# A change to a kernel

A Trainium2 kernel in raw Bass. Each change is traced through the code before it is run; then its result is given, and at the end why.

## The inputs

From the reference program:

~~~python
D_MODEL = 1024
BATCH = 1
SEQ = 512
DEPTH = 2
N_CONV_LAYERS = DEPTH // 2
N_ATTN_LAYERS = DEPTH - N_CONV_LAYERS
N_HEADS = 8
HEAD_DIM = D_MODEL // (2 * N_HEADS)
V_HEAD_DIM = 2 * HEAD_DIM
CONV_WIDTH = 31
FFN_CONV_WIDTH = 3
D_FF = ((8 * D_MODEL // 3 + 255) // 256) * 256
N_BUCKETS = 32
MAX_DISTANCE = 128
MAX_EXACT = N_BUCKETS // 2
Q_BLOCK = 128
EPS = 1e-6
DEPTH_2 = 1
A_HEADS = 8
A_HEAD_DIM = 64
A_WIDTH = A_HEADS * A_HEAD_DIM
IDX_HEADS = 4
IDX_DIM = 64
TOPK_MAX = 256
B_HEADS = 8
B_NOPE_DIM = 64
B_ROPE_DIM = 32
B_QK_DIM = B_NOPE_DIM + B_ROPE_DIM
B_V_DIM = 64
B_WIDTH = B_HEADS * B_V_DIM
Q_LORA = 256
KV_LORA = 128
ROPE_THETA = 10000.0
REL_BUCKETS = 32
REL_MAX_DIST = 128
N_BRANCHES = 2
D_FF_2 = 4 * D_MODEL
NEG_INF = -1e30
IN_SIZES = (A_WIDTH, A_HEAD_DIM, A_HEAD_DIM, IDX_HEADS * IDX_DIM, IDX_DIM, IDX_HEADS,
            Q_LORA, KV_LORA, B_ROPE_DIM, N_BRANCHES * D_MODEL)
D_IN = sum(IN_SIZES)
_drawn_inputs = setup_inputs
def setup_inputs(seed=0):
    out = dict(first_inputs(seed))
    for name, value in second_inputs(seed + 1).items():
        if name != "x":
            out[name + "_2"] = value
    return out
def setup_inputs(seed=0):
    import zlib
    import numpy as np
    out = dict(_drawn_inputs(seed))
    spreads = {}
    factors = {'cm_b1': 4.041,
     'cm_ln_b': 3.046,
     'lam': 3.021,
     'ffn_dwb': 3.052,
     'attn_norm_g_2': 7.311,
     'b_gate_2': 8.0,
     'q_latent_norm_g_2': 8.0,
     'kv_latent_norm_g_2': 8.0,
     'mlp_norm_g_2': 4.028,
     'final_norm_g_2': 2.769}
    for name, (base, spread) in spreads.items():
        noise = np.random.default_rng([zlib.crc32(name.encode()), seed]).standard_normal(out[name].shape)
        drawn = base * np.exp(spread * noise) if base else spread * noise
        out[name] = __import__('jax').numpy.asarray(drawn.astype(out[name].dtype))
    for name, factor in factors.items():
        out[name] = (out[name] * factor).astype(out[name].dtype)
    return out
~~~

## The kernel

This version passes the check below. Parts that the changes do not touch are left out, as marked.

~~~python
import math
from contextlib import ExitStack
import numpy as np
import concourse.bass as bass
from concourse import mybir
# ... lines 6 to 11 stand in the diff
P = 128
S = 512
D = 1024
DT = 8
F1 = 2816
F2 = 4096
H = 8
NB = 32
EPS = 1e-6
BIG = 8e30
CONV = 31
PAD = CONV - 1
LAMBDA_INIT = 0.8 - 0.6 * math.exp(-0.3 * 1)
NSTG = 4
NRAW = 3
NW = 3
AHEAD = 2
# ... lines 29 to 35 stand in the diff
    places, at = {}, 0
    for name, n in order:
        places[name] = at
        at += n // P
    return order, places, at
def thresholds():
    n = np.maximum(np.arange(0, 200), 1).astype(np.float32)
    large = 16 + (np.log(n / np.float32(16)) / np.float32(math.log(8.0)) * np.float32(16)).astype(np.int32)
    bucket = np.where(np.arange(0, 200) < 16, np.arange(0, 200), np.minimum(large, 31))
    return np.array([-1e9] + [float(np.argmax(bucket >= b)) for b in range(1, NB)], np.float32)
def constant_table():
    p = np.arange(P)
    thr = thresholds()[p % NB]
    sc1 = 4 * np.arange(64)[None, :] + (p // NB)[:, None] - P + thr[:, None]
    own = (p[:, None] // NB == np.arange(4)[None, :]).astype(np.float32)
    iq = np.broadcast_to(np.arange(P)[None, :], (P, P))
    f = (10000.0 ** (-np.arange(0, 32, 2, dtype=np.float32) / np.float32(32))).astype(np.float32)
    inv = np.tile(f, 8)
    is_cos = (p // 32 == 2).astype(np.float32)
    a = np.where(p // 32 == 2, -1.0, np.where(p // 16 == 6, -1.0, 1.0))
    b = is_cos * (math.pi / 2)
    return np.concatenate([sc1, thr[:, None], own, iq, inv[:, None], is_cos[:, None], a[:, None], b[:, None]],
                          axis=1).astype(np.float32)
C_SC1, C_THR, C_OWN, C_IQ, C_INV, C_COS, C_A, C_B, C_N = 0, 64, 65, 69, 197, 198, 199, 200, 201
# ... lines 60 to 63 left out
def weight_plan():
    plan = []
    def gemm(name, k0, k1, cols):
        for c in cols:
            for i, n in kparts(k1 - k0):
                plan.append((name, k0 + i, n, c, 256))
# ... lines 70 to 101 left out
def turns():
    for unit in (2048.0, 1.0):
        rest, parts = 2 * math.pi, []
# ... lines 105 to 108 left out
class Queue:
# ... lines 110 to 116 left out
    def do(self, fn, waits=(), signal=True):
# ... lines 118 to 120 left out
        self.items.append((fn, self.sem if signal else None, 1))
        return (self.sem, self.count)
    def dma(self, fn, sem, waits=()):
        self.wait(*waits)
        self.items.append((fn, sem, 16))
# ... lines 126 to 133 left out
class Ring:
    def __init__(self, bufs):
        self.bufs, self.free, self.n = bufs, [() for _ in bufs], 0
    def take(self):
        i = self.n % len(self.bufs)
        self.n += 1
        free, self.free[i] = self.free[i], None
        assert free is not None, "a buffer taken before it was left"
        return i, self.bufs[i], free
def program(nc, ins, out, stop=None):
    _, place, NV = vector_places()
    plan = weight_plan()
    ctx = ExitStack()
    with ctx:
# ... lines 148 to 150 left out
        def sb(shape, dt=F32, where=None):
            names[0] += 1
            return (where or ctx).enter_context(nc.sbuf_tensor(f"t{names[0]}", shape, dt))
        T, V, A, G, SP = (Queue(sem(f"s_{x}")) for x in ("pe", "dve", "act", "pool", "sp"))
        banks = [ctx.enter_context(nc.psum_tensor(f"bank{i}", [P, S], F32)) for i in range(8)]
        def act(out_, in_, func, w=(), bias=0.0, scale=1.0, accum=None):
            if accum is None:
                return A.do(lambda e: e.activation(out_, in_, func, bias=bias, scale=scale), w)
            return A.do(lambda e: e.activation(out_, in_, func, bias=bias, scale=scale, accum_out=accum), w)
        def stt(out_, in0, scalar, in1, op0, op1, w=()):
            return V.do(lambda e: e.scalar_tensor_tensor(out=out_, in0=in0, scalar=scalar, in1=in1, op0=op0, op1=op1), w)
        def tt(out_, in0, in1, op, w=(), q=V):
            return q.do(lambda e: e.tensor_tensor(out_, in0, in1, op), w)
        def ts(out_, in0, s1, s2, op0, op1=None, w=(), q=V):
            if op1 is None:
                return q.do(lambda e: e.tensor_scalar(out_, in0, s1, None, op0), w)
            return q.do(lambda e: e.tensor_scalar(out_, in0, s1, s2, op0, op1), w)
        def copy(out_, in_, w=(), q=V):
            return q.do(lambda e: e.tensor_copy(out_, in_), w)
        def recip(out_, in_, w=()):
            return V.do(lambda e: e.reciprocal(out_, in_), w)
        def ttr(out_, in0, in1, scale, start, op0, op1, accum, w=()):
            return V.do(lambda e: e.tensor_tensor_reduce(out_, in0, in1, scale, start, op0, op1, accum), w)
        def mm(out_, lhsT, rhs, start, stop_, w=(), signal=False):
            return T.do(lambda e: e.matmul(out_, lhsT, rhs, start=start, stop=stop_, skip_group_check=True), w, signal)
        def turn(out_, in_, w=(), signal=False):
            return T.do(lambda e: e.transpose(out_, in_, ident[:, :]), w, signal)
        def mm3(out_, l, r, start, stop_, w=(), signal=False):
            mm(out_, l[0], r[0], start, False, w)
            mm(out_, l[0], r[1], False, False)
            return mm(out_, l[1], r[0], False, stop_, (), signal)
# ... lines 182 to 184 left out
        stg = [sb([P, 1024]) for _ in range(NSTG)]
        whi = [sb([P, 1024], F32R) for _ in range(NW)]
        wlo = [sb([P, 1024], F32R) for _ in range(NW)]
        vec = sb([P, NV])
        cst = sb([P, C_N])
        tab = sb([P, 40 + 256])
        ones = sb([P, P])
        ident = sb([P, P])
        causal = sb([P, S])
# ... lines 194 to 208 stand in the diff
        smalls = [0]
        def cols(n):
            smalls[0] += n
            return small[:, smalls[0] - n:smalls[0]]
        mhalf = cols(4)
        t_ones = V.do(lambda e: e.memset(ones[:, :], 1.0))
        t_half = G.do(lambda e: e.memset(mhalf, -0.5))
        t_id0 = G.do(lambda e: e.memset(ident[:, :], 0.0))
        t_id = G.do(lambda e: e.affine_select(out=ident[:, :], in_=ident[:, :], pattern=[[-1, P]],
# ... lines 218 to 222 left out
        for name, _, n, _, c in plan:
            offs.append(at.get(name, 0))
            at[name] = offs[-1] + P * n * c
        free_stg = [()] * NSTG
        state = {"dma": 0, "split": 0, "next": 0, "used": 0}
        halves, done_w = {}, {}
        def fetch():
# ... lines 230 to 232 left out
            name, _, n, _, c = plan[j]
            src = ins[name][offs[j]:offs[j] + P * n * c].rearrange("(p l) -> p l", p=P)
            dst = stg[j % NSTG][:, 0:n * c]
            SP.dma(lambda e: e.dma_start(dst, src), s_stg[j % NSTG], free_stg[j % NSTG])
# ... lines 237 to 240 left out
        def split(j):
            _, _, n, _, c = plan[j]
            k = state["used"]
            state["used"] += 1
            L = n * c
            src, hi, lo = stg[j % NSTG][:, 0:L], whi[k % NW][:, 0:L], wlo[k % NW][:, 0:L]
            w = [done_w.get(k - NW)]
            a = act(hi, src, ACT.Copy, [arrived(j)] + w)
            v = tt(lo, src, hi.bitcast(F32), ALU.subtract, [a] + w)
            halves[j] = (hi.rearrange("p (k c) -> p k c", c=c), lo.rearrange("p (k c) -> p k c", c=c), (a, v), k)
        def block(name, k0):
            j = state["next"]
            assert plan[j][:2] == (name, k0), (plan[j], name, k0)
            state["next"] += 1
# ... lines 255 to 258 left out
                free_stg[i % NSTG] = (halves[i][2][1],)
                fetch()
            return halves[j]
        mod_plan = [(0, ch, k) for ch in range(6) for k in range(DT)] + [(1, ch, k) for ch in range(6) for k in range(DT)]
        rctx = ExitStack()
        raw = [sb([P, D], F32, rctx) for _ in range(NRAW)]
        s_raw = [sem(f"s_raw{i}") for i in range(NRAW)]
        rstate = {"dma": 0, "next": 0}
        def fetch_raw(w=()):
# ... lines 268 to 274 stand in the diff
            j = rstate["next"]
# ... lines 276 to 281 stand in the diff
        t_x += [None] * 4
        for t in range(4, DT):
            load(XT[:, t, :], ins["xT"].rearrange("(t p) s -> p t s", p=P)[:, t, :], s_in[t])
            t_x[t] = (s_in[t], 32)
            t_x[t - 4] = (s_in[t], 32)
        for _ in range(NSTG):
            fetch()
        t_cst = load(cst[:, :], ins["cst"], s_in[1])
        t_tab = load(tab[:, :], ins["tab"], s_in[2])
# ... lines 291 to 294 left out
            def take(self):
                i = self.ids[self.n % len(self.ids)]
                self.n += 1
                free, self.free[i] = self.free[i], None
                assert free is not None, "a bank taken before it was left"
                return i, banks[i], free
        acc = Banks([0, 1, 2, 3, 4])
        msc = Banks([5])
        nrm = Banks([6])
        spread = Banks([7])
        beside = []
        def aside():
            for g in beside:
                next(g, None)
        def gemm(name, X, k0, k1, evac, groups=1):
            for g in range(groups):
# ... lines 311 to 326 stand in the diff
                for m, (b, bank, tok) in enumerate(tiles):
                    fr = evac(2 * g + m, b, bank, tok)
                    if fr is not None:
                        acc.free[b] = tuple(fr)
                aside()
        def gemm_tok(name, X, width, groups, evac):
            for g in range(groups):
                tiles = [acc.take() for _ in range(2)]
                toks = [None] * 4
                for i, n in kparts(DT):
                    hi, lo, tw, k = block(name, i)
                    for q in range(n):
                        xh, xl, tx = X(i + q)
                        for tb in range(4):
                            c = slice(tb * P, (tb + 1) * P)
                            first, last = i + q == 0, i + q == DT - 1
                            o = 256 * (tb % 2)
                            tok = mm3(tiles[tb // 2][1][:, o:o + width], (xh[:, c], xl[:, c]), (hi[:, q, :], lo[:, q, :]),
                                      first and tb % 2 == 0, last, list(tw) + list(tx) + (list(tiles[tb // 2][2]) if first else []),
                                      last or (q == n - 1 and tb == 3))
                            if last:
                                toks[tb] = tok
                    done_w[k] = tok
                for x, (b, bank, _) in enumerate(tiles):
                    for y in range(2):
                        fr = evac(g, 2 * x + y, bank[:, 256 * y:256 * y + width], [toks[2 * x], toks[2 * x + 1]])
# ... lines 353 to 375 stand in the diff
                nrm.free[self.b] = (t,)
                stat4.free[0] = stat4r.free[0] = ()
                if power:
                    t = tt(r, v, mhalf, ALU.pow, [t, t_half, Sums.read], G)
                    v = r
                i, d, fr = diag.take()
                b, bank, bfr = spread.take()
                for tb in range(4):
                    td = ts(d[:, tb * P:(tb + 1) * P], ident[:, :], v[:, tb:tb + 1], None, ALU.mult, None, [t, t_id] + list(fr))
                    tp = mm(bank[:, tb * P:(tb + 1) * P], ones[:, :], d[:, tb * P:(tb + 1) * P], True, True,
                            [td, t_ones] + list(bfr), tb == 3)
                Sums.read = td
                diag.free[i] = (tp,)
                return b, bank, tp
        Sums.read = None
        stat4, stat4r = Ring([cols(4)]), Ring([cols(4)])
        def norm_of(tiles, toks, count):
            s = Sums(len(tiles))
            for a, t in zip(tiles, toks):
                s.add(a, [t])
            return s.over_partitions(count)
        def split_into(hi, lo, src, w, bias=None, wr=()):
            if bias is None:
                a = act(hi, src, ACT.Copy, list(w) + list(wr))
                v = tt(lo, src, hi.bitcast(F32), ALU.subtract, [a] + list(w) + list(wr))
            else:
                a = act(hi, src, ACT.Identity, list(w) + list(wr), bias=bias)
                v = stt(lo, src, bias, hi.bitcast(F32), ALU.add, ALU.subtract, [a] + list(w) + list(wr))
# ... lines 404 to 406 left out
        tx = list(t_x)
# ... lines 408 to 411 left out
        def make_h(r, gain, bias, gtok, keep=False):
            rb, bank, tr = r
            wr = ((T.sem, T.count),)
            lows = []
            def low():
                t, i, b, ta, tv = lows.pop(0)
# ... lines 418 to 423 left out
            for t in range(DT):
                i, b, fr = tmp.take()
                tv = stt(b[:, :], x_tile(t), gain[:, t:t + 1], bank[:, :], ALU.mult, ALU.mult, [tx[t], tr, gtok] + list(fr))
                if bias is None:
                    ta = act(Hh[:, t, :], b[:, :], ACT.Copy, [tv] + list(wr))
                else:
                    ta = act(Hh[:, t, :], b[:, :], ACT.Identity, [tv] + list(wr), bias=bias[:, t:t + 1])
                lows.append((t, i, b, ta, tv))
# ... lines 432 to 434 left out
            if not keep:
                spread.free[rb] = (tv,)
        def add_to_x(Y, ty, r, gain, gtok):
# ... lines 438 to 440 left out
            def add():
                t, i, b, tv = adds.pop(0)
                tx[t] = tt(x_tile(t), x_tile(t), b[:, :], ALU.add, [tv, tx[t]])
                tmp.free[i] = (tx[t],)
                s.add(x_tile(t), [tx[t]])
            for t in range(DT):
                i, b, fr = tmp.take()
                tv = stt(b[:, :], Y[:, t, :], gain[:, t:t + 1], bank[:, :], ALU.mult, ALU.mult, [ty[t], tr, gtok] + list(fr))
                adds.append((t, i, b, tv))
                if len(adds) > 1:
                    add()
            add()
            spread.free[rb] = (tv,)
            return s
        class Squared:
            def __init__(self, Y, ty):
                self.s, self.Y, self.ty, self.late = Sums(DT), Y, ty, []
            def add(self, m):
# ... lines 459 to 501 stand in the diff
        def scaled_gain(l, ch, g):
            o = gain_cols()
            return o, stt(o, modv[:, 48 * l + 8 * ch:48 * l + 8 * ch + 8], 1.0, vcol("norm_g", 32 * l + 8 * g, 8),
                          ALU.add, ALU.mult, [tmod[l, ch], t_vec])
        def gated_gain(l, ch, g):
            o = gain_cols()
            return o, tt(o, modv[:, 48 * l + 8 * ch:48 * l + 8 * ch + 8], vcol("norm_g", 32 * l + 8 * g, 8),
                         ALU.mult, [tmod[l, ch], t_vec])
        def shift(l, ch):
            return modv[:, 48 * l + 8 * ch:48 * l + 8 * ch + 8]
        def store(t):
            dst, src = out.rearrange("(t p) s -> p t s", p=P)[:, t, :], x_tile(t)
            SP.dma(lambda e: e.dma_start(dst, src), s_out, [tx[t]])
# ... lines 515 to 518 left out
        def play():
            blk = ctx.enter_context(nc.Block())
            blk.sync(SP.play)
            blk.tensor(T.play)
# ... lines 523 to 525 left out
        def settle():
            return tuple((q.sem, q.count) for q in (T, V, A, G))
        with ExitStack() as ph:
            s = Sums(DT)
            for t in range(DT):
                s.add(x_tile(t), [tx[t]])
            all_of(modulation([(0, 0), (0, 1)]))
            g, tg = scaled_gain(0, 1, 0)
            U = sb([P, DT, PAD + S], F32, ph)
# ... lines 535 to 582 left out
            order = list(range(DT - N_CONV_PE))
# ... lines 584 to 601 left out
            Y = U[:, :, PAD:]
            ty = [None] * DT
# ... lines 604 to 619 left out
        def ffn_phase(l, xs, end, also=None):
            with ExitStack() as ph:
                HIDh = sb([P, FIRST_HALF, S], F32R, ph)
                HIDl = sb([P, FIRST_HALF, S], F32R, ph)
                Y = sb([P, DT, S], F32, ph)
# ... lines 625 to 630 left out
                ty = [None] * DT
                ysq = None
                hid_read = end
                for part, (a, b) in enumerate(FFN_CHUNKS):
                    hid = [None] * (b - a)
                    for j in range(a // 2, b // 2):
                        parts = {}
                        def evac(m, bk, bank, tok, j=j, parts=parts, a=a, hid=hid):
                            ch = 2 * j + m % 2
# ... lines 640 to 645 left out
                            t2 = stt(o[:, 2:S], bank[:, 0:S - 2], vec[:, w3 + c:w3 + c + 1], o[:, 2:S],
# ... lines 647 to 667 left out
                    hid_read = ((T.sem, T.count),)
# ... lines 669 to 680 left out
        class Core:
# ... lines 682 to 687 left out
            def scores(self, it):
                N = it["N"]
# ... lines 690 to 693 left out
            def soft(self, it):
                N = it["N"]
                it["P"] = []
                for b, bank, t0 in it["S"]:
# ... lines 698 to 702 left out
                    t2 = act(p[:, 0:N], p[:, 0:N], ACT.Exp, [t1], bias=m, scale=-1.0, accum=z)
                    it["P"].append((i, p, z, t2))
            def weigh(self, it):
                N = it["N"]
                i, p, z, t = it["P"][0]
                r = self.col()
                if len(it["P"]) == 1:
                    t1 = recip(r, z, [t])
                    tp = ts(p[:, 0:N], p[:, 0:N], r, None, ALU.mult, None, [t1])
                else:
                    i2, p2, z2, t2 = it["P"][1]
# ... lines 714 to 718 left out
                    tp = stt(p[:, 0:N], p[:, 0:N], r, p2[:, 0:N], ALU.mult, ALU.add, [t1, t5])
                    self.pr.free[i2] = (tp,)
                it["W"] = (i, p, tp)
            def turned(self, it):
                N = it["N"]
                i, p, tp = it["W"]
# ... lines 725 to 732 left out
            def values(self, it):
                k, a, tc = it["aT"]
                dst, w = it["dest"]()
                nk = it["N"] // P
                for kb in range(nk):
                    v, tv = it["v"](kb)
                    tok = mm(dst, v, a[:, kb * P:(kb + 1) * P], kb == 0, kb == nk - 1, [tc, tv] + list(w), kb == nk - 1)
                self.aT.free[k] = (tok,)
                it["done"](tok)
            def run(self, items):
                flow, done = [], 0
                for it in items:
                    flow.append(it)
                    self.step(flow, len(flow) - 1)
                    yield
                for x in range(4):
                    self.step(flow, len(flow) + x)
                    yield
# ... lines 751 to 755 left out
                if at(i - 2):
                    self.turned(at(i - 2))
                if at(i):
                    self.soft(at(i))
                if at(i - 1):
                    self.weigh(at(i - 1))
                if at(i - 3):
                    self.values(at(i - 3))
        def bias_tables(tb, tm_, dst, ngroups, qcols, scol, waits, w_dst):
# ... lines 765 to 779 stand in the diff
                t2 = act(dst[:, :, 64 * m:64 * m + 64], src, ACT.Copy, [t1] + list(w_dst))
                msc.free[b] = (t2,)
                yield t2
# ... lines 783 to 792 stand in the diff
            Vt = sb([P, 4, D], F32, ph)
            Bm = sb([P, H, S], F32, ph)
            aT = Ring([sb([P, S], F32, ph) for _ in range(2)])
            pr = Ring([sb([P, S], F32, ph) for _ in range(4)])
            stat = sb([P, 8 * 4 * 7], F32, ph)
            lamw = sb([P, 64], F32, ph)
            lc = sb([P, 8], F32, ph)
            for x in range(4):
                pr.free[x] = end
            aT.free[0] = aT.free[1] = end
            r = xs.over_partitions(D)
            make_h(r, vcol("kv_norm_g", 0, 8), None, t_vec, keep=True)
            g, tg = scaled_gain(1, 1, 0)
            lv = tab[:, 40:40 + 256]
            t0 = ttr(lamw[:, :], lv[:, 0:64], lv[:, 64:128], 1.0, 0.0, ALU.mult, ALU.add, lc[:, 0:1], [t_tab] + list(end))
            t1 = ttr(lamw[:, :], lv[:, 128:192], lv[:, 192:256], 1.0, 0.0, ALU.mult, ALU.add, lc[:, 1:2], [t0])
            t2 = act(lc[:, 2:4], lc[:, 0:2], ACT.Exp, [t1])
            t3 = tt(lc[:, 4:5], lc[:, 3:4], lc[:, 2:3], ALU.subtract, [t2])
            t_lam = ts(lc[:, 5:6], lc[:, 4:5], -LAMBDA_INIT, None, ALU.add, None, [t3])
            t_sub = ts(lc[:, 6:7], vcol("subln_g"), 1.0 - LAMBDA_INIT, None, ALU.mult, None, [t_vec, t3])
            Tb, t_tb = table(0, ph, end)
# ... lines 814 to 820 stand in the diff
                for h in range(H):
                    t0 = ts(Bm[:, h, 0:256], causal[:, 0:256], tab[:, 32 + h:33 + h], 8.0, ALU.add, ALU.mult, [t_causal, t_tab] + list(end))
                    t1 = tt(Bm[:, h, 384:512], Bm[:, h, 384:512], causal[:, 384:512], ALU.add, [t0, last])
                    t_bias[h] = (t0, t1)
                    yield
            tk, tq, t_v = [None] * DT, [None] * DT, [None] * 4
            tables = biases()
            beside[:] = [tables]
            def evac(m, b, bank, tok):
# ... lines 830 to 832 left out
            def evac_v(g, tb, cols_, toks):
                t_v[tb] = act(Vt[:, tb, 256 * g:256 * g + 256], cols_, ACT.Copy, toks + list(end))
                return t_v[tb]
# ... lines 836 to 843 left out
            h_read = ((T.sem, T.count),)
# ... lines 845 to 847 left out
            def diff_item(h, qb):
                N = P * (qb + 1)
                def dest():
                    if qb == 0:
                        cur[h] = obanks.take()
                    _, bank, fr = cur[h]
                    return bank[:, qb * P:(qb + 1) * P], (fr if qb == 0 else ())
                def done(tok):
                    if qb < 3:
                        return
                    b, bank, _ = cur[h]
# ... lines 859 to 881 left out
            Y, ty = Kt, [None] * DT
            ysq = Squared(Y, ty)
            k_read = ((T.sem, T.count),)
# ... lines 885 to 902 left out
        with ExitStack() as ph:
            GT = sb([P, 16, S], F32, ph)
            Msel = sb([P, 1280], F32, ph)
            AK = sb([P, S], F32, ph)
# ... lines 907 to 912 left out
            with ExitStack() as pm:
                QM = sb([P, 4, S], F32, pm)
                KM = sb([P, 4, S], F32, pm)
# ... lines 916 to 921 left out
                IQ, IK, CQ = QM[:, 0:2, :], QM[:, 2, :], VB
# ... lines 923 to 941 left out
                def rotate(dst, bank, tok, w):
# ... lines 943 to 946 left out
                    t2 = tt(dst[64:96, :], b[64:96, :], b3[64:96, :], ALU.add, [t0, t1] + list(w))
# ... lines 948 to 950 left out
                def evac(m, b, bank, tok):
                    if m == 7:
                        t1, t2 = rotate(KM[:, 0, :], bank, [tok], list(end) + [t_pos])
                        for x in range(1, 4):
                            t2 = act(KM[64:96, x, :], KM[64:96, 0, :], ACT.Copy, [t2] + list(end))
                        tz[7] = t2
                        return (t1,)
                    dst = [IQ[:, 0, :], IQ[:, 1, :], IK, AK[:, :], CQ[:, 0, :], CQ[:, 1, :], CQ[:, 2, :]][m]
# ... lines 959 to 969 left out
                def best():
                    t_sel[0] = act(Msel[:, 0:P], causal[:, S - P:S], ACT.Copy, [t_causal] + list(end))
                    ta = None
                    for qb in range(1, 4):
                        N = P * (qb + 1)
# ... lines 975 to 990 left out
                        src = sc
                        for _ in range(16):
# ... lines 993 to 997 left out
                            src = wk
# ... lines 999 to 1030 left out
                t_iread = (T.sem, T.count)
                y_wr = (t_iread,)
                hi, lo, tw, k = block("w_uv", 0)
# ... lines 1034 to 1047 left out
                def mla_heads(j):
                    wr = [t_iread] + list(qk_read.get(j - 2, ()))
                    got = []
                    hi, lo, tw, k = block("w_uq", 0)
                    for x in range(2):
# ... lines 1053 to 1059 left out
                        t1, t2 = rotate(q, bank, [t0], wr)
# ... lines 1061 to 1063 left out
                    hi, lo, tw, k = block("w_uk", 0)
# ... lines 1065 to 1073 left out
                def mla_item(h, qb, toks):
                    N = P * (qb + 1)
                    x = 2 * ((h // 2) % 2) + h % 2
                    def dest():
                        if qb == 0:
                            cur[h] = obanks.take()
                        _, bank, fr = cur[h]
                        return bank[0:64, qb * P:(qb + 1) * P], (fr if qb == 0 else ())
                    def done(tok):
                        if qb < 3:
                            return
                        qk_read[h // 2] = (tok,)
                        b, bank, _ = cur[h]
                        if h % 2 == 0:
                            pend[h // 2] = diag.take()
# ... lines 1089 to 1091 left out
                        if h % 2:
                            tyb[h // 2] = split_into(YBh[:, h // 2, :], YBl[:, h // 2, :], o[:, :], [t0], None, y_wr)
                            diag.free[i] = tyb[h // 2]
                    return {"N": N, "in1": causal[:, S - N:S], "tin1": [t_causal], "scale": 96.0 ** -0.5,
                            "comps": [(QM[0:96, x, qb * P:(qb + 1) * P], KM[0:96, x, 0:N], toks)],
                            "v": lambda kb: (VB[:, kb, 64 * h:64 * h + 64], t_vb), "dest": dest, "done": done}
                def mla_items():
                    made = {0: mla_heads(0)}
                    for j in range(4):
                        for n in range(8):
                            yield mla_item(2 * j + n // 4, n % 4, made[j][n // 4])
                            if n == 4 and j < 3:
                                made[j + 1] = mla_heads(j + 1)
                all_of(core.run(mla_items()))
            end2 = settle()
            with ExitStack() as pa:
                B2 = [sb([P, H, S], F32, pa) for _ in range(2)]
                posq = sb([P, S], F32, pa)
                sc2 = sb([P, P], F32, pa)
# ... lines 1111 to 1120 stand in the diff
                obanks = Banks([6, 7])
                msc = Banks([4, 5])
                tya = [[None] * 4, [None] * 4]
                ready_b, b2_read = {}, {0: [t_sc2], 1: [t_sc2]}
                def biases(qb):
                    N = P * (qb + 1)
# ... lines 1127 to 1133 stand in the diff
                    got = []
                    for h in range(H):
                        got.append(tt(B[:, h, 0:N], B[:, h, 0:N], Msel[:, QOFF[qb]:QOFF[qb] + N], ALU.add, [last, t_sel[qb]]))
                        yield
                    ready_b[qb] = got
                def dsa_item(h, qb, cur):
                    N = P * (qb + 1)
                    rows = slice(64 * (h % 2), 64 * (h % 2) + 64)
                    def dest():
                        if h % 4 == 0:
                            cur[h // 4] = obanks.take()
                        _, bank, fr = cur[h // 4]
                        return bank[0:64, (h % 4) * P:(h % 4 + 1) * P], (fr if h % 4 == 0 else ())
                    def done(tok):
                        if h % 4 < 3:
                            return
                        b, bank, _ = cur[h // 4]
                        i, o, fr = diag.take()
# ... lines 1152 to 1157 left out
                        tya[h // 4][qb] = split_into(YAh[:, c, qb * P:(qb + 1) * P], YAl[:, c, qb * P:(qb + 1) * P],
                                                     ov, [t0, t1], None, y_wr)
                        diag.free[i] = tya[h // 4][qb]
                    return {"N": N, "in1": B2[qb % 2][:, h, 0:N], "tin1": [ready_b[qb][h]], "scale": 0.125,
                            "comps": [(AQ[rows, h // 2, qb * P:(qb + 1) * P], AK[rows, 0:N], [taq[h // 2], tz[3]])],
                            "v": lambda kb: (AV[:, kb, :], t_av), "dest": dest, "done": done}
                def dsa_items():
                    all_of(biases(0))
                    for qb in range(4):
# ... lines 1167 to 1174 left out
                        b2_read[qb % 2] = [(V.sem, V.count)]
                all_of(core.run(dsa_items()))
                msc = Banks([5])
            end2 = settle()
            if stop in ("ya", "yb"):
# ... lines 1180 to 1182 left out
                for t in range(4):
                    dst = out.rearrange("(t p) s -> p t s", p=P)[:, t, :]
# ... lines 1185 to 1216 left out
        with ExitStack() as ph:
# ... lines 1218 to 1221 left out
            for part, (a, b) in enumerate(FF2_CHUNKS):
                hid = [None] * 16
                def evac(m, b, bank, tok, hid=hid, hid_read=hid_read):
                    i, o, fr = tmp.take()
                    t0 = act(o[:, :], bank[:, :], ACT.Relu, [tok] + list(fr))
                    t1 = tt(o[:, :], o[:, :], o[:, :], ALU.mult, [t0])
                    tmp.free[i] = hid[m] = split_into(HIDh[:, m, :], HIDl[:, m, :], o[:, :], [t1], None, hid_read)
                    return (t0,)
                gemm("ff1", HX, 0, DT, evac, 8)
                if part == 1:
                    xsq = Squared(XT, tx)
                def evac_y(m, b, bank, tok, part=part):
                    tx[m] = tt(x_tile(m), x_tile(m), bank[:, :], ALU.add, [tok, tx[m]])
                    if part == 1:
                        xsq.add(m)
                    return (tx[m],)
                gemm("ff2", lambda q: (HIDh[:, q, :], HIDl[:, q, :], hid[q]), a, b, evac_y, 4)
                hid_read = ((T.sem, T.count),)
        _, rb, tr = xsq.s.over_partitions(D)
        for t in range(DT):
            tx[t] = stt(x_tile(t), x_tile(t), vcol("final_norm_g_2", t), rb[:, :], ALU.mult, ALU.mult, [tx[t], tr, t_vec])
            store(t)
        SP.wait((s_out, 16 * DT))
        play()
def pack(w, blocks):
    parts = []
    for _, k, n, c, width in blocks:
        b = w[k * P:(k + n) * P, c:c + width].reshape(n, P, width)
        parts.append(np.ascontiguousarray(b.transpose(1, 0, 2)).reshape(-1))
    return np.concatenate(parts)
def layout(inputs):
    a = {k: np.asarray(v) for k, v in inputs.items()}
# ... lines 1254 to 1259 stand in the diff
    none = np.zeros((1, H), np.float32)
    got["tab"] = np.concatenate(
        [np.tile(r1, (4, 1)), np.tile(np.concatenate([none, r1[:-1]]), (4, 1)),
         np.tile(r2, (4, 1)), np.tile(np.concatenate([none, r2[:-1]]), (4, 1)),
         np.tile(r1[NB - 1:], (P, 1)), np.tile(a["lam"][0].reshape(1, 256), (P, 1))], axis=1)
    got["pos_q"] = np.ascontiguousarray(np.broadcast_to(pos[None, :], (P, S)))
    got["pos_k"] = np.ascontiguousarray(np.repeat(pos.reshape(P, 4).T, NB, axis=0))
    w = {"cm_w1": a["cm_w1"][0], "cm_w2": a["cm_w2"][0], "w_k": a["w_k"], "w_v": a["w_v"], "w_q": a["w_q"][0],
         "w_o": a["w_o"][0]}
# ... lines 1269 to 1272 left out
    cuts = np.cumsum([512, 64, 64, 256, 64, 4, 256, 128, 32])
    aq, ak, av, iq, ik, iw, cq, ckv, kr, gates = np.split(z, cuts, axis=1)
    krs = np.concatenate([kr[:, 16:], kr[:, :16]], axis=1)
    w["z_ch"] = np.concatenate([iq, ik, ik, ak, ak, cq, ckv, ik, kr, krs, aq], axis=1)
    w["z_tok"] = np.concatenate([av, iw], axis=1)
    w["gates"] = gates
    uq = a["w_uq_2"][0].reshape(256, 8, 96)
    w["w_uq"] = np.concatenate([uq, uq[:, :, 80:96], uq[:, :, 64:80]], axis=2).reshape(256, 1024)
    ukv = a["w_ukv_2"][0].reshape(128, 8, 128)
    w["w_uk"] = ukv[:, :, :64].reshape(128, 512)
    w["w_uv"] = ukv[:, :, 64:].reshape(128, 512)
# ... lines 1284 to 1290 stand in the diff
    return got
def kernel(**inputs):
    import concourse.bacc as _bacc
    from concourse.bass_utils import run_bass_kernel_spmd as _run
    arrays = layout(inputs)
    nc = _bacc.Bacc("TRN2", target_bir_lowering=False, num_devices=1)
    ins = {n: nc.dram_tensor(f"in_{n}", v.shape, mybir.dt.from_np(v.dtype), kind="ExternalInput").ap()
           for n, v in arrays.items()}
    out = nc.dram_tensor("out", (D, S), F32, kind="ExternalOutput").ap()
    program(nc, ins, out)
    r = _run(nc, [{f"in_{n}": v for n, v in arrays.items()}], core_ids=[0])
    return np.ascontiguousarray(np.asarray(r.results[0]["out"]).T)[None]
~~~

## The check

Each version is built for the chip and then run in the instruction-level simulator with its race detector on. The run must end, and the outputs must be finite and agree with the reference within bounds. A version can fail by a data race, a semaphore race, a deadlock, NaN or inf, wrong values, a read of memory that it has not written, or a refusal by the build. The simulator fills memory that was never written with NaN and refuses most reads of bytes that still belong to an earlier tile.

## Change 1, to the kernel above

~~~diff
--- before.py
+++ after.py
@@ -6,6 +6,7 @@
 F32 = mybir.dt.float32
 F32R = mybir.dt.float32r
 I32 = mybir.dt.int32
+BF16 = mybir.dt.bfloat16
 ALU = mybir.AluOpType
 ACT = mybir.ActivationFunctionType
 AX = mybir.AxisListType
@@ -29,7 +30,7 @@
 FIRST_HALF = 12
 N_CONV_PE = 2
 def vector_places():
-    order = [("c", D), ("mod_b", 2 * 6 * D), ("norm_g", 2 * 4 * D), ("cm_b1", 2 * D), ("cm_dw", CONV * D),
+    order = [("mod_b", 2 * 6 * D), ("norm_g", 2 * 4 * D), ("cm_b1", 2 * D), ("cm_dw", CONV * D),
              ("cm_dwb", D), ("cm_ln_g", D), ("cm_ln_b", D), ("cm_b2", D), ("kv_norm_g", D), ("subln_g", P),
              ("ffn_dw", 2 * 3 * 2 * F1), ("ffn_dwb", 2 * 2 * F1), ("attn_norm_g_2", D), ("b_gate_2", 2 * D),
              ("q_latent_norm_g_2", 256), ("kv_latent_norm_g_2", P), ("mlp_norm_g_2", D), ("final_norm_g_2", D)]
@@ -194,15 +195,18 @@
         small = sb([P, 64])
         tmp = Ring([sb([P, S]) for _ in range(4)])
         sq = Ring([sb([P, S]) for _ in range(2)])
-        diag = Ring([sb([P, S])])
+        diag = Ring([sb([P, S]) for _ in range(2)])
+        steps = Ring([sb([P, S], BF16) for _ in range(3)])
         gains = sb([P, 8 * 8])
         modv = sb([P, 96])
         s_stg = [sem(f"s_stg{i}") for i in range(NSTG)]
         s_in = [sem(f"s_in{i}") for i in range(8)]
         s_out = sem("s_out")
+        loads = {}
         def load(dst, src, s, w=()):
             SP.dma(lambda e: e.dma_start(dst, src), s, w)
-            return (s, 16)
+            loads[id(s)] = loads.get(id(s), 0) + 16
+            return (s, loads[id(s)])
         t_vec = load(vec[:, :], ins["vec"], s_in[0])
         def vcol(name, i=0, n=1):
             return vec[:, place[name] + i:place[name] + i + n]
@@ -268,7 +272,7 @@
             j = rstate["dma"]
             if j < len(mod_plan):
                 l, ch, k = mod_plan[j]
-                dst, src = raw[j % NRAW][:, :], ins[f"mod_w{l}"][k * P:(k + 1) * P, ch * D:(ch + 1) * D]
+                dst, src = raw[j % NRAW][:, :], ins[f"mod_w{l}"][ch * D + k * P:ch * D + (k + 1) * P, :]
                 SP.dma(lambda e: e.dma_start(dst, src), s_raw[j % NRAW], w)
                 rstate["dma"] += 1
         def raw_block(l, ch, k):
@@ -276,6 +280,8 @@
             assert mod_plan[j] == (l, ch, k) and j < rstate["dma"]
             rstate["next"] += 1
             return raw[j % NRAW], (s_raw[j % NRAW], 16 * (j // NRAW + 1))
+        c_act = sb([P, D], F32, rctx)
+        t_c = load(c_act[:, :], ins["c"], s_in[3])
         for _ in range(NRAW):
             fetch_raw()
         t_x = [load(XT[:, t, :], ins["xT"].rearrange("(t p) s -> p t s", p=P)[:, t, :], s_in[4 + t % 4]) for t in range(4)]
@@ -311,16 +317,18 @@
                 tiles = [acc.take() for _ in range(2)]
                 for i, n in kparts(k1 - k0):
                     hi, lo, tw, k = block(name, k0 + i)
-                    for q in range(n):
+                    ends = i + n == k1 - k0
+                    order = [(q, m) for q in range(n) for m in range(2)]
+                    for q, m in sorted(order, key=lambda x: x[1]) if i + n == k1 - k0 else order:
                         xh, xl, tx = X(i + q)
-                        for m, (_, bank, fr) in enumerate(tiles):
-                            ws = hi[:, q, m * P:(m + 1) * P], lo[:, q, m * P:(m + 1) * P]
-                            first, last = i + q == 0, i + q == k1 - k0 - 1
-                            tok = mm3(bank[:, :], ws, (xh, xl), first, last,
-                                      list(tw) + list(tx) + (list(fr) if first else []),
-                                      last or (q == n - 1 and m == 1))
-                            if last:
-                                tiles[m] = (*tiles[m][:2], tok)
+                        _, bank, fr = tiles[m]
+                        ws = hi[:, q, m * P:(m + 1) * P], lo[:, q, m * P:(m + 1) * P]
+                        first, last = i + q == 0, i + q == k1 - k0 - 1
+                        tok = mm3(bank[:, :], ws, (xh, xl), first, last,
+                                  list(tw) + list(tx) + (list(fr) if first else []),
+                                  last or (q == n - 1 and m == 1))
+                        if last:
+                            tiles[m] = (*tiles[m][:2], tok)
                     done_w[k] = tok
                     if i + n < k1 - k0:
                         aside()
@@ -353,23 +361,40 @@
                     acc.free[b] = (fr,)
         class Sums:
             def __init__(self, n):
-                self.n, self.i = n, 0
+                self.n, self.i, self.begun = n, 0, False
                 self.b, self.bank, self.fr = nrm.take()
-            def add(self, tile, toks, square=True):
+            def add(self, tile, toks, square=True, early=False):
                 if square:
                     i, s, fr = sq.take()
                     t = act(s[:, :], tile, ACT.Square, list(toks) + list(fr))
                     src, w = s, [t]
                 else:
                     t, src, w = None, tile, list(toks)
+                if early:
+                    if self.i == 0:
+                        self.part = diag.take()
+                        t2 = copy(self.part[1][:, :], src[:, :], w + list(self.part[2]))
+                    else:
+                        t2 = tt(self.part[1][:, :], self.part[1][:, :], src[:, :], ALU.add, w + [self.added])
+                    sq.free[i] = (t2,)
+                    self.added = t2
+                    self.i += 1
+                    if early == "last":
+                        tok = self.products(self.part[1], [t2])
+                        diag.free[self.part[0]] = (tok,)
+                    return t
                 self.i += 1
+                tok = self.products(src, w)
+                if square:
+                    sq.free[i] = (tok,)
+                return t
+            def products(self, src, w):
+                first, last = not self.begun, self.i == self.n
+                self.begun = True
                 for tb in range(4):
                     self.tok = mm(self.bank[:, tb:tb + 1], src[:, tb * P:(tb + 1) * P], ones[:, 0:1],
-                                  self.i == 1 and tb == 0, self.i == self.n, [t_ones] + w + (list(self.fr) if self.i == 1 else []),
-                                  tb == 3)
-                if square:
-                    sq.free[i] = (self.tok,)
-                return t
+                                  first and tb == 0, last, [t_ones] + w + (list(self.fr) if first else []), tb == 3)
+                return self.tok
             def over_partitions(self, count, power=True):
                 v, r = stat4.take()[1], stat4r.take()[1]
                 t = ts(v, self.bank[:, 0:4], 1.0 / count, EPS if power else 0.0, ALU.mult, ALU.add, [self.tok])
@@ -459,43 +484,24 @@
                 self.late.append(m)
                 while len(self.late) > 2 or (self.late and m == DT - 1):
                     q = self.late.pop(0)
-                    self.s.add(self.Y[:, q, :], [self.ty[q]])
+                    self.s.add(self.Y[:, q, :], [self.ty[q]], early={5: "last", 6: False, 7: False}.get(q, True))
         gain_n = [0]
         def gain_cols():
             gain_n[0] += 8
             return gains[:, gain_n[0] - 8:gain_n[0]]
-        c_act = cols(8)
-        macc = Ring([sb([P, D], F32, rctx) for _ in range(2)])
-        t_cact = act(c_act, vcol("c", 0, 8), ACT.Silu, [t_vec])
+        t_cact = act(c_act[:, :], c_act[:, :], ACT.Silu, [t_c])
         tmod = {}
         def modulation(chunks):
-            ends = []
-            def finish_chunk(l, ch, i, m, tv):
-                bi, bank, bfr = msc.take()
-                for t in range(DT):
-                    tp = mm(bank[:, t:t + 1], m[:, t * P:(t + 1) * P], ones[:, 0:1], True, True,
-                            [tv, t_ones] + list(bfr), t == DT - 1)
-                macc.free[i] = (tp,)
-                yield
+            for l, ch in chunks:
                 a = 48 * l + 8 * ch
-                tmod[l, ch] = tt(modv[:, a:a + 8], bank[:, 0:8], vcol("mod_b", a, 8), ALU.add, [tp, t_vec])
-                msc.free[bi] = (tmod[l, ch],)
-            for l, ch in chunks:
-                i, m, fr = macc.take()
                 for k in range(DT):
                     wb, tw = raw_block(l, ch, k)
-                    if k == 0:
-                        tv = ts(m[:, :], wb[:, :], c_act[:, 0:1], None, ALU.mult, None, [tw, t_cact] + list(fr))
-                    else:
-                        tv = stt(m[:, :], wb[:, :], c_act[:, k:k + 1], m[:, :], ALU.mult, ALU.add, [tw, tv])
-                    fetch_raw([tv])
-                    if ends and k:
-                        next(ends[0], None)
-                        if k == 3:
-                            ends.pop()
-                    yield
-                ends.append(finish_chunk(l, ch, i, m, tv))
-            yield from ends[0]
+                    t = ttr(wb[:, :], wb[:, :], c_act[:, :], 1.0, 0.0, ALU.mult, ALU.add, modv[:, a + k:a + k + 1], [tw, t_cact])
+                    fetch_raw([t])
+                    if k < DT - 1:
+                        yield
+                tmod[l, ch] = tt(modv[:, a:a + 8], modv[:, a:a + 8], vcol("mod_b", a, 8), ALU.add, [t, t_vec])
+                yield
         def all_of(g):
             for _ in g:
                 pass
@@ -765,15 +771,16 @@
             for m in range(ngroups // 16):
                 b, bank, fr = msc.take()
                 for u in range(4):
-                    i, st, sfr = tmp.take()
+                    i, st, sfr = steps.take()
                     for x in range(4):
                         g = 16 * m + 4 * u + x
                         t0 = ts(st[:, x * P:(x + 1) * P], qcols, scol(g), None, ALU.is_ge, None, list(waits) + list(sfr))
                     for x in range(4):
                         g = 4 * u + x
-                        t1 = mm(bank[:, 32 * g:32 * g + 32], st[:, x * P:(x + 1) * P], tb, True, True,
-                                [t0, tm_] + list(fr), x == 3)
-                    tmp.free[i] = (t1,)
+                        for y in range(3):
+                            t1 = mm(bank[:, 32 * g:32 * g + 32], st[:, x * P:(x + 1) * P], tb[:, y, :], y == 0, y == 2,
+                                    [t0, tm_] + list(fr), x == 3 and y == 2)
+                    steps.free[i] = (t1,)
                     if u < 3:
                         yield None
                 src = bank[:, :].rearrange("p (j h) -> p h j", h=H)
@@ -783,10 +790,15 @@
         def table(at, where, w):
             d = sb([P, H], F32, where)
             t = sb([P, 4 * H], F32, where)
+            parts = sb([P, 3, 4 * H], BF16, where)
             t0 = tt(d[:, :], tab[:, at:at + 8], tab[:, at + 8:at + 16], ALU.subtract, [t_tab] + list(w))
             for i in range(4):
                 t1 = ts(t[:, 8 * i:8 * i + 8], d[:, :], cst[:, C_OWN + i:C_OWN + i + 1], 8.0, ALU.mult, ALU.mult, [t0, t_cst])
-            return t, t1
+            for y in range(3):
+                t1 = copy(parts[:, y, :], t[:, :], [t1])
+                if y < 2:
+                    t1 = tt(t[:, :], t[:, :], parts[:, y, :], ALU.subtract, [t1])
+            return parts, t1
         with ExitStack() as ph:
             Qt = sb([P, DT, S], F32, ph)
             Kt = sb([P, DT, S], F32, ph)
@@ -814,7 +826,7 @@
             t_bias = [None] * H
             def biases():
                 last = None
-                for t0 in bias_tables(Tb[:, :], t_tb, Bm[:, :, 256:512], 64, cst[:, C_IQ:C_IQ + P],
+                for t0 in bias_tables(Tb, t_tb, Bm[:, :, 256:512], 64, cst[:, C_IQ:C_IQ + P],
                                       lambda g: cst[:, C_SC1 + g:C_SC1 + g + 1], [t_cst], end):
                     last = t0
                     yield
@@ -1111,10 +1123,10 @@
                 stat = sb([P, 8 * 4 * 3], F32, pa)
                 posqi = B2[0][:, 0, :].bitcast(I32)
                 poski = B2[0][:, 1, 0:P].bitcast(I32)
-                load(posqi, ins["pos_q"], s_in[3], end2)
-                t_pk = load(poski, ins["pos_k"], s_in[1], end2)
-                t_pq = copy(posq[:, :], posqi, [(s_in[3], 32)] + list(end2))
-                t0 = copy(sc2[:, :], poski, [(s_in[1], 32)] + list(end2))
+                t_pqi = load(posqi, ins["pos_q"], s_in[3], end2)
+                t_pki = load(poski, ins["pos_k"], s_in[1], end2)
+                t_pq = copy(posq[:, :], posqi, [t_pqi] + list(end2))
+                t0 = copy(sc2[:, :], poski, [t_pki] + list(end2))
                 t_sc2 = ts(sc2[:, :], sc2[:, :], cst[:, C_THR:C_THR + 1], None, ALU.add, None, [t0])
                 Tb, t_tb = table(16, pa, end2)
                 core = Core(stat, [0, 1, 2], [3], sq, pr)
@@ -1127,7 +1139,7 @@
                     B = B2[qb % 2]
                     last = None
                     for m in range(N // 64):
-                        for t0 in bias_tables(Tb[:, :], t_tb, B[:, :, 64 * m:64 * m + 64], 16, posq[:, qb * P:(qb + 1) * P],
+                        for t0 in bias_tables(Tb, t_tb, B[:, :, 64 * m:64 * m + 64], 16, posq[:, qb * P:(qb + 1) * P],
                                               lambda g, m=m: sc2[:, 16 * m + g:16 * m + g + 1], [t_pq, t_sc2], b2_read[qb % 2]):
                             last = t0 or last
                             yield
@@ -1254,6 +1266,7 @@
     order, _, _ = vector_places()
     got = {"vec": np.ascontiguousarray(np.concatenate([a[n].reshape(-1, P) for n, _ in order], axis=0).T),
            "cst": constant_table(),
+           "c": np.ascontiguousarray(np.tile(a["c"].reshape(1, D), (P, 1))),
            "xT": np.ascontiguousarray(a["x"][0].T)}
     pos = a["positions_2"][0]
     r1, r2 = a["rel_bias"], a["rel_bias_2"]
@@ -1284,7 +1297,7 @@
     w["br_a"], w["br_b"], w["w_out"] = a["w_branch_a_2"][0], a["w_branch_b_2"][0], a["w_out_2"][0]
     w["ff1"], w["ff2"] = a["w_ff1_2"][0], a["w_ff2_2"][0]
     for l in range(2):
-        got[f"mod_w{l}"] = np.ascontiguousarray(a["mod_w"][l])
+        got[f"mod_w{l}"] = np.ascontiguousarray(a["mod_w"][l].T)
     plan = weight_plan()
     for name in dict.fromkeys(b[0] for b in plan):
         got[name] = pack(w[name], [b for b in plan if b[0] == name])
~~~

### Trace

1. The hunks, in order.
   - BF16 name added.
   - "c" leaves `vec`.
   - `diag` grows to 2 buffers; `steps` is a new ring of 3 bf16 [P,512]; `load` counts per semaphore.
   - `fetch_raw` reads a transposed `mod_w`.
   - `c_act` is [P,1024] in `rctx`, loaded on `s_in[3]`.
   - `gemm` runs m-major in the last part.
   - `Sums` gains an `early` path; `Squared` uses it.
   - `modulation` becomes `ttr` on VectorE.
   - `bias_tables` uses bf16 `steps` and three products; `table` makes three bf16 parts.
   - Position loads use returned counts; `layout` adds "c" and transposes `mod_w`.

2. Modulation values. `got["mod_w{l}"]` is now [6D, D]. The fetch takes rows `ch*D+k*P` to `+P`, all D columns: partition p holds weights of output ch*D+k*128+p. `ttr` multiplies by silu(c), the same on each partition, and sums into `modv[:, a+k]`. The old layout put output t*128+p of the chunk in column t; k now plays t. "mod_b" comes through `reshape(-1, P)` then `.T`, so column a+k agrees. The elementwise output overwrites `wb` in place at the same address; nothing reads it later. `fetch_raw([t])` waits for that instruction.

3. Does `tmod` wait for all eight columns? It waits on t of k=7, a count on V's own semaphore. The Trainium skill (VectorE page) states that DRAIN alone does not make a same-engine read-after-write safe. V increments in order on a strict FIFO, so count t implies the earlier seven. Closed.

4. Semaphore of c: `load(c_act, ins["c"], s_in[3])` comes first and returns 16. `t_x` for t=0..3 uses `s_in[4 + t % 4]`, that is 4..7: 16 each. For t=4..7, `load` on `s_in[t]` makes 32, and the code writes `(s_in[t], 32)` to both. Thus `t_c` has `s_in[3]` at 16 alone. Could a later load on `s_in[3]` let a wait for 16 be met by mixed increments? The position load on `s_in[3]` waits `end2`, a settle of T, V, A, G, after ACT's Silu has long finished; Silu waited for 16. Its expected value is `loads` = 32, equal to the old literal. Before, the old 32 for `pos_q` implied another earlier load on `s_in[3]`. Which?

5. The old code waited `(s_in[3], 32)` after one visible load on it, and `(s_in[1], 32)` after `t_cst` plus `pos_k`. So some earlier load used `s_in[3]`, perhaps that of `causal` or of a position array in omitted lines 291-294. With c first, such a load through `load` returns 32 and `pos_q` returns 48. Does `t_c`=16 then mix with it? If both are in flight, c's wait for 16 can be met by increments of the second DMA. The skill's DMA page says that two DMAs in flight sharing one semaphore can pass early. What is the other load?

6. Candidates among the inputs: "vec", "cst", "tab", "c", "xT", "pos_q", "pos_k", weights, `mod_w`. An initial `pos_q` load is plausible in the second layer, where rotate uses `[t_pos]`: `list(end) + [t_pos]`. The rope angle needs positions broadcast, so `t_pos` follows a `pos_q` load in omitted lines 923-941. By the old literals that is the first load on `s_in[3]`, inside the phase where waits use `end`, a settled tuple. The load must write a phase buffer, so it must wait for `end`, after ACT's Silu. The line is left out, so its wait literal is unseen. If written as `t = load(...)`, it now gets 32. If written as a literal 16, it would pass early. The change altered `load` to return counts and repaired the later pair; no hunk touches the first, consistent with its using the return value. `t_pk` was similarly a returned value.

7. Other users of changed return values: `t_vec` 16, `t_cst` 16, `t_tab` 16, `t_x` 16 in old and new for t=0..3, then overwritten with 32. `pos_k` on `s_in[1]`: 16+16=32, agreeing. Two waits by id(s) are stable while the sem objects live in `s_in`.

8. `t_x` for t<4 shares `s_in[4+t]` with t+4, but waits for 32 in all: full total. Sound.

9. Space: removed `macc` 2×4096 bytes in `rctx`; added `c_act` 4096 there, so the early phase loses 4096. Permanent additions: `diag` 2048, `steps` 3×1024=3072, less 32 for vec: about +5.1 KiB permanent; `parts` adds 192 bytes per table. Where is the peak? The attention phase prints Qt, Kt, Vt, each 16 KiB (Vt 4×1024×4=16 KiB), Bm 16, aT 4, pr 8, stat 896 bytes: 77 KiB. Permanent: `stg` 16, `whi` 12, `wlo` 12, XT 16 and Hh plus its low half 32 are partly left out; tab, cst, ones, ident, causal about 5; tmp 8, sq 4, diag 4, steps 3. That is near 115 KiB, 192 in total against 208. The second layer has GT 32, Msel 5, AK 2, QM and KM 16, and left-out tensors; B2 adds 32. Total there cannot be formed.

10. Does c_act in `rctx` outlive its use? `rctx` was closed formerly after modulation, with `raw` and `macc` in it. `c_act` is read only by `ttr`, whose completion gates the same point. Before, `c_act` was in `small`; only modulation read it. The close must follow a settled V. `small` columns shrink by 8.

11. `Sums.early`. Squared passes q=0..4 as True, 5 "last", 6 and 7 False. q=0: i=0, `diag.take`, copy into part with waits [ACT t] and the diag buffer's free. q=1..4: `tt` in place waits `self.added`. `sq.free[i]=(t2,)`. q=5: i becomes 6, then `products(part)`: first true since `begun` False, last `6==8` false. q=6: i=7, start false. q=7: i=8, last. Start is set only on tb==0 of the first: the skill's PSUM page says first_mm clears the bank's bits, so tb=1..3 overwrite and later ones add. `fr` of nrm is waited on first. `late`: m=DT-1 drains all, m<7 drains above two; order 0..7.

12. Is `diag` taken twice while unfreed? Between q=0 and q=5 one buffer is held, free None. Other takes: `over_partitions` takes and frees one; `mla done` takes in `pend[h//2]`; `done` in `dsa_item` takes and frees one. With 2 buffers the ring alternates: part takes slot 0; one over_partitions takes slot 1 and frees; a second would take slot 0 held as None and assert. During Squared's gemm, does an over_partitions run twice? For `ffn` Y the last chunk's gemm evac only adds. For attention, `ysq = Squared(Y, ty)` follows the items; conv Y likewise runs alone or with modulation, which no longer takes anything. The w_out gemm in layer 2 may do so too, unseen. In ff2, `xsq` exists with no norm beside. `diag` retained by `pend` needs h even to h odd, with in between `mla` items only; unchanged.

13. Are `ty[q]` or `tx[q]` finished when ACT squares? The wait lists them. Does `add_to_x` or another caller use return t? Early also returns the ACT token. In-place `tt` by V reads s from ACT with w. Good.

14. `gemm` order: in the final part sorted by m is stable, so q runs 0..n-1 for m=0, then m=1. `first` for m=1 when K fits in one part: fr waited then. Signals: last for each m, plus (q==n-1,m==1) coinciding. `tx` is overwritten inside the loop locally only. `done_w[k]=tok` is m=1's last, the final instruction. In ordinary parts tok at q=n-1,m=1 is signalled. An unsignalled tok is not used. X(i+q) called twice per q: a function with side effects? HX and HID lambdas are indexing.

15. `mm` with bf16 `st` and bf16 `tb[:, y, :]`: both operands bf16, fp32 PSUM. st holds 0 or 1, exact. Parts: copy rounds t to bf16, subtract residue, three parts give 24 bits. Copy to bf16 waits t1; `tt` reads mixed fp32 and bf16 operands, legal. Each group start=y==0: start of group g+1 clears bits bank-wide, yet group g is complete, data kept. y=1,2 adds with its own bits set. `t0` waits: only the last ts on V, in order.

16. Ring `steps`: 3 buffers, freed by T's x==3,y==2 signal. The generator yields hold none. `tb` shape [P,3,32] passed as tensor `parts`, indexed `tb[:, y, :]` yields an AP. `table`'s t1 loops to end with copy y=2, V order covering all three.

17. `ttr` in-place output with `accum` fp32 into `modv`: start 0.0. Same form as the passing lamw call, but with out equal to in0. A one-to-one overlap reads before it writes; tensor-tensor has no 2-port mode. Raw fetch w waits V's t.

18. The forecast: the riskiest new access is `t_c` on shared `s_in[3]`, closed for the printed loads by `end2` ordering; the omitted rope load's literal and the layer-2 space remain. A pass is expected.

Verdict before the run: it passes the check (chance of passing: 77 in 100).

### Result

The version passed the check.

## Why change 1 passed

A near version failed with a data race:

~~~text
RaceCondition: Single-core race (core 0)
READ(t28) without proper synchronization with prior op WRITE(t28) which is DVE instruction #348, but this READ is only synchronized with DVE instructions through #341.
Prior Instruction I-12460 : DVE TensorCopy wait:S[s_act]>=139 out=[dt.float32@t28_set:[[512, 128], [1, 512]]] in=[dt.float32@t25_set:[[512, 128], [1, 512]]]  update:S[s_dve]++1
Current Instruction I-12462 : DVE TensorTensor wait:S[s_act]>=141 out=[dt.float32@t28_set:[[512, 128], [1, 512]]] in=[dt.float32@t28_set:[[512, 128], [1, 512]], dt.float32@t26_set:[[512, 128], [1, 512]]] op=AluOpType.add  update:S[s_dve]++1
~~~

From that version to this one (the hunks that bear on the fault; 3 others are left out):

~~~diff
--- before.py
+++ after.py
@@ -373,6 +376,7 @@
                         t2 = copy(self.part[1][:, :], src[:, :], w + list(self.part[2]))
                     else:
-                        t2 = tt(self.part[1][:, :], self.part[1][:, :], src[:, :], ALU.add, w)
+                        t2 = tt(self.part[1][:, :], self.part[1][:, :], src[:, :], ALU.add, w + [self.added])
                     sq.free[i] = (t2,)
+                    self.added = t2
                     self.i += 1
                     if early == "last":
~~~

The place most open to breaking is the new running sum in `Sums.add`, where VectorE updates one `diag` buffer in place. The first call writes it with `copy(self.part[1][:, :], src[:, :], ...)`. Every later early call reads and rewrites it with `tt`, whose waits are `w + [self.added]`. Here `w` is only the ACT token of the square, and `self.added = t2` carries the VectorE token of the previous update.

The near version passed `w` alone. Its run names the pair: I-12460, the TensorCopy, is DVE instruction #348 and writes t28. I-12462, the TensorTensor, reads t28, waits only `S[s_act]>=141`, and is covered on DVE through #341. The missing wait is the one that `self.added` supplies.

The deciding rule comes from the message and from the Trainium skill's VectorE page: queue order and DRAIN do not make a same-engine read-after-write safe. That page also says one intervening DVE op removes the staleness in its measurement. The printed ids do not show whether one lies between.

At "last", `self.products(self.part[1], [t2])` makes the matmuls wait for the final add, and `diag.free` takes their token. Three other hunks of the near diff are left out, so what they change is not shown; the message concerns only t28.

On a chip. No chip run of this version is shown, and a pass in the simulator leaves that open.

The trace in hindsight. The forecast was right. Step 11 decided it: it notes that `tt` in place "waits `self.added`". It gives no reason why that wait matters, and step 18 names `t_c` as the riskiest access instead.

Step 9 is false in "about +5.1 KiB permanent": 2048 + 3072 - 32 = 5088 bytes, or 4.97 KiB. Step 10 is false in "`c_act` is read only by `ttr`": the in-place `act(c_act[:, :], c_act[:, :], ACT.Silu, [t_c])` reads it too.

Step 4 is false in "Its expected value is `loads` = 32, equal to the old literal": the old wait for 32 already implied an earlier load on `s_in[3]`, so with c added the semaphore total for `pos_q` is 48, as step 5 says for a load through `load`. Steps 5 and 6 guess at that earlier load. Steps 9, 10 and 12 lean on left-out allocations, the close of `rctx` and left-out calls of `over_partitions`, which takes `diag`. The pass settles for the simulator that the build finds space, no ring assertion fires and no wait on `s_in[3]` is flagged.

To carry over. When a change adds a running sum that VectorE updates in place, check that each update waits on the token of the previous VectorE write, besides the token of the engine that made the new term.
